# Two-layer trunk: gated recurrence, differential attention, and two convolutional FFNs

A Trainium2 kernel in Tile, and a series of changes to it. Each change is traced through the code, then its result is given.

The kernel streams weights in units of up to eight 128-column blocks, cuts each into a high and a low fp32r part, and accumulates three matmuls per block into PSUM tiles of tag "acc", except for two outputs that use the banks of one spare tile of tag "S". Activations are kept transposed as sixteen [128, 288] chunks, 32 sample columns followed by 256 prompt columns, also split into high and low parts. `Stream` holds deferred stages: each unit index first runs the stages due at it, then forces any stage its matmuls need, so evacuation, recurrence, softmax and norms interleave with the weight stream. Tags "S" (one slot of two banks) and "A" (two slots of one bank) serve gates, scores, transposes and sums in PSUM, and the pools `rgp`, `ffn0`, `attn` and `ffn1` take over the same SBUF in turn. Semaphores and slot hand-overs come from tracked tile accesses in the order in which the stages are issued.

## The inputs

The reference program's inputs, by name, type and shape:

~~~text
x_prompt: float32 [1, 256, 2048]
x_sample: float32 [1, 32, 2048]
state_rglru_conv: float32 [1, 1, 3, 2048]
state_rglru_h: float32 [1, 1, 2048]
cache_attn_k: float32 [1, 1, 256, 16, 128]
cache_attn_v: float32 [1, 1, 256, 8, 256]
state_ffn_conv: float32 [2, 1, 2, 11264]
rg_norm: float32 [1, 2048]
rg_w_in: float32 [1, 2048, 4096]
rg_conv_w: float32 [1, 4, 2048]
rg_conv_b: float32 [1, 2048]
rg_gate_w: float32 [1, 16, 128, 256]
rg_gate_b: float32 [1, 16, 256]
rg_log_lambda: float32 [1, 2048]
rg_w_out: float32 [1, 2048, 2048]
at_norm: float32 [1, 2048]
at_w_qkv: float32 [1, 2048, 6144]
at_lambda: float32 [1, 4, 128]
at_subln: float32 [1, 256]
at_w_out: float32 [1, 2048, 2048]
ffn_norm: float32 [2, 2048]
ffn_w_up: float32 [2, 2048, 11264]
ffn_conv_w: float32 [2, 3, 11264]
ffn_conv_b: float32 [2, 11264]
ffn_w_down: float32 [2, 5632, 2048]
final_norm: float32 [2048]
~~~

## The kernel

This version passes the check below.

~~~python
import math
from contextlib import ExitStack
import numpy as np
import concourse.bacc as bacc
import concourse.bass as bass
import concourse.tile as tile
from concourse import bass_utils, mybir
from concourse.masks import make_identity
F32 = mybir.dt.float32
F32R = mybir.dt.float32r
I32 = mybir.dt.int32
AF = mybir.ActivationFunctionType
OP = mybir.AluOpType
AX = mybir.AxisListType
P = 128
D = 2048
NS, NP = 32, 256
T = NS + NP
KC = D // P
DFF = 5632
NF = DFF // P
HALF = NF // 2
NH = 8
EPS = 1e-6
NEG = -1e30
LAM0 = 0.8 - 0.6 * math.exp(-0.3 * 1)
SCALE = 128.0 ** -0.5
REC_W = 296
REC_N = 292
REC_P = 36
UP_W = 292
UP_N = 290
UP_P = 34
RG_COLS = {}
FF_COLS = {}
def _cols(table, parts):
    off = 0
    for name, n in parts:
        table[name] = (off, n)
        off += n
    return off
N_RG = _cols(RG_COLS, [("norm", KC), ("cw", 4 * KC), ("cb", KC), ("gb", 2 * KC), ("ll", KC),
                       ("h0", KC), ("hist", 3 * KC), ("an", KC), ("sub", 2), ("fin", KC)])
N_FF = _cols(FF_COLS, [("n0", KC), ("n1", KC)]
             + [(f"{k}{l}", n * 2 * NF) for l in range(2) for k, n in (("w", 3), ("b", 1), ("h", 2))])
class Stream:
    def __init__(self):
        self.units = []
        self.pending = []
        self.done = set()
        self.seq = 0
    def at(self, due, fn):
        self.pending.append((due, self.seq, fn))
        self.seq += 1
    def chain(self, base, *stages):
        if stages:
            lag, fn = stages[0]
            def run():
                fn()
                self.chain(base, *stages[1:])
            self.at(base + lag, run)
    def run_due(self, now):
        while True:
            ready = [e for e in self.pending if e[0] <= now]
            if not ready:
                return
            e = min(ready, key=lambda a: (a[0], a[1]))
            self.pending.remove(e)
            e[2]()
    def force(self, keys):
        while any(k not in self.done for k in keys):
            e = min(self.pending, key=lambda a: (a[0], a[1]))
            self.pending.remove(e)
            e[2]()
def trunk(ctx, tc, d, prefetch=5, ahead=3):
    nc = tc.nc
    S = Stream()
    const = ctx.enter_context(tc.tile_pool(name="const", bufs=1))
    main = ctx.enter_context(tc.tile_pool(name="main", bufs=1))
    wpool = ctx.enter_context(tc.tile_pool(name="wpool", bufs=4))
    com = ctx.enter_context(tc.tile_pool(name="com", bufs=2))
    pacc = ctx.enter_context(tc.tile_pool(name="pacc", bufs=4, space=bass.MemoryType.PSUM))
    psS = ctx.enter_context(tc.tile_pool(name="psS", bufs=1, space=bass.MemoryType.PSUM))
    psA = ctx.enter_context(tc.tile_pool(name="psA", bufs=2, space=bass.MemoryType.PSUM))
    xx = [main.tile([P, 2 * T], F32, tag=f"x{c}", name=f"x{c}") for c in range(KC // 2)]
    x = [xx[c // 2][:, (c % 2) * T:(c % 2 + 1) * T] for c in range(KC)]
    xh = [main.tile([P, T], F32R, tag=f"xh{c}", name=f"xh{c}") for c in range(KC)]
    xl = [main.tile([P, T], F32R, tag=f"xl{c}", name=f"xl{c}") for c in range(KC)]
    Hh = [main.tile([P, T], F32R, tag=f"Hh{c}", name=f"Hh{c}") for c in range(KC)]
    Hl = [main.tile([P, T], F32R, tag=f"Hl{c}", name=f"Hl{c}") for c in range(KC)]
    crg = const.tile([P, N_RG], F32, tag="crg", name="crg")
    cff = const.tile([P, N_FF], F32, tag="cff", name="cff")
    ones = const.tile([P, P], F32, tag="ones", name="ones")
    ident = const.tile([P, P], F32, tag="ident", name="ident")
    lam = const.tile([P, 4], F32, tag="lam", name="lam")
    spc = const.tile([P, 5, KC], F32, tag="spc", name="spc")
    subc = const.tile([P, 2], F32, tag="subc", name="subc")
    st_conv = const.tile([P, KC, 2, 3], F32, tag="st_conv", name="st_conv")
    st_h = const.tile([P, KC, 2], F32, tag="st_h", name="st_h")
    st_ff = const.tile([P, 2 * NF, 2, 2], F32, tag="st_ff", name="st_ff")
    def rg(name, i, n=1):
        o = RG_COLS[name][0] + i
        return crg[:, o:o + n]
    def ff(name, i, n=1):
        o = FF_COLS[name][0] + i
        return cff[:, o:o + n]
    def r32(t):
        return t.bitcast(F32)
    def split(hi, lo, src):
        nc.scalar.activation(hi, src, AF.Copy)
        nc.vector.tensor_sub(lo, src, r32(hi))
    def norm_hi(c, gcol):
        nc.scalar.activation(xh[c], x[c], AF.Copy, scale=gcol)
    def norm_lo(c, gcol, key):
        nc.vector.scalar_tensor_tensor(xl[c], x[c], gcol, r32(xh[c]), op0=OP.mult, op1=OP.subtract)
        S.done.add((key, c))
    acc_box = {}
    def norm_sq(c, odd=False):
        sq = com.tile([P, T], F32, tag="sq", name="sq", bufs=4)
        nc.scalar.activation(sq, x[c], AF.Square)
        if c == 0:
            acc_box["a"] = com.tile([P, T], F32, tag="ssq", name="ssq", bufs=1)
            nc.gpsimd.tensor_copy(acc_box["a"], sq)
        elif odd:
            if c == 1:
                acc_box["b"] = rgp.tile([P, T], F32, tag="t", name="ssq1", bufs=4)
                nc.vector.tensor_copy(acc_box["b"], sq)
            else:
                nc.vector.tensor_add(acc_box["b"], acc_box["b"], sq)
        elif c == KC - 1:
            acc_box["b"] = sq
        else:
            nc.gpsimd.tensor_add(acc_box["a"], acc_box["a"], sq)
    def rsqrt_steps(total, n, tag):
        v = com.tile([P, T], F32, tag="nv", name="nv", bufs=1)
        z = com.tile([P, T], F32, tag="nz", name="nz", bufs=1)
        y = com.tile([P, T], F32, tag=tag, name=tag, bufs=1)
        def guess():
            nc.vector.tensor_scalar(v, total, 1.0 / n, EPS, op0=OP.mult, op1=OP.add)
            nc.vector.tensor_scalar(y.bitcast(I32), v.bitcast(I32), -0.5, float(0x5F3759DF),
                                    op0=OP.mult, op1=OP.add)
        def cubic():
            nc.vector.tensor_mul(z, y, y)
            nc.vector.tensor_mul(z, z, v)
            nc.vector.scalar_tensor_tensor(z, z, -10.0 / 3.0, z, op0=OP.add, op1=OP.mult)
            nc.vector.scalar_tensor_tensor(y, z, 5.0, y, op0=OP.add, op1=OP.mult)
        def newton():
            nc.vector.tensor_mul(z, y, y)
            nc.vector.scalar_tensor_tensor(z, z, -0.5 * (3.0 / 8.0) ** 3, v, op0=OP.mult, op1=OP.mult)
            nc.vector.scalar_tensor_tensor(y, z, 1.5 * 3.0 / 8.0, y, op0=OP.add, op1=OP.mult)
        return y, guess, cubic, newton
    rb_box = {}
    def norm_row(key):
        ps = psA.tile([P, 512], F32, tag="A", name="ssq_ps")
        nc.tensor.matmul(ps[:, :T], ones, acc_box["a"], start=True, stop=False)
        nc.tensor.matmul(ps[:, :T], ones, acc_box["b"], start=False, stop=True)
        rb_box["r"], *steps = rsqrt_steps(ps[:, :T], D, "rb")
        for f in steps:
            f()
        S.done.add((key, "r"))
    def evac_scaled(dst, ps, key):
        S.force([(key, "r")])
        nc.vector.tensor_mul(dst, ps, rb_box["r"][:, :ps.shape[-1]])
    def tile_units(src, m, k0, cuts, hi, lo, need, done, bank=None):
        st = {"ps": None, "bank": bank}
        out = []
        n = sum(cuts)
        a = 0
        for w in cuts:
            ks = list(range(a, a + w))
            out.append(dict(src=src[m, :, (k0 + a) * P:(k0 + a + w) * P], ks=ks, hi=hi, lo=lo, st=st,
                            first=a == 0, last=a + w == n, need=[need(k) for k in ks], done=done,
                            pre=None))
            a += w
        return out
    def phase(tiles, group):
        out = []
        head, rest = tiles[:group], tiles[group:]
        for i in range(max(len(t) for t in head)):
            for t in head:
                if i < len(t):
                    out.append(t[i])
        for t in rest:
            out += t
        S.units += out
        return out
    def residual_done(m, gcol, key, final, late=0):
        def done(i, ps):
            def s1():
                nc.vector.tensor_add(x[m], x[m], ps[:, :T])
                if final is None:
                    return
                if final:
                    norm_sq(m)
                    nc.scalar.activation(x[m], x[m], AF.Copy, scale=gcol)
                    S.done.add((key, m))
                    return
                if late == 0:
                    s2()
                else:
                    S.at(i + 1 + late, s2)
            def s2():
                norm_hi(m, gcol)
                norm_sq(m)
                S.at(i + 2 + late, lambda: norm_lo(m, gcol, key))
            S.at(i + 1, s1)
            if final is not None and m == KC - 1:
                S.at(i + 3, lambda: norm_row(key))
        return done
    rgp_cm = tc.tile_pool(name="rgp", bufs=2)
    rgp = rgp_cm.__enter__()
    pools = {"rg": (rgp_cm, rgp)}
    recbuf = [rgp.tile([P, REC_W], F32, tag=f"rec{i}", name=f"rec{i}", bufs=1) for i in range(2)]
    lamb = rgp.tile([P, 4, P], F32, tag="lamb", name="lamb", bufs=1)
    rgs = {}
    gws = {}
    def gate_weights_load(n):
        raw = rgp.tile([P, 256], F32, tag="gwr", name="gwr")
        nc.sync.dma_start(raw, d["w_gate"][n])
        gws[n] = raw
    def gate_weights_split(n):
        hi = rgp.tile([P, 256], F32R, tag="gwh", name="gwh")
        lo = rgp.tile([P, 256], F32R, tag="gwl", name="gwl")
        split(hi, lo, gws[n])
        gws[n] = (hi, lo)
    def rec_done(n):
        def done(i, ps):
            buf = recbuf[n % 2]
            e = rgs[n] = {}
            k = n % 2
            def s1():
                gate_weights_load(n)
                nc.gpsimd.tensor_copy(buf[:, 0:3], rg("hist", 3 * n, 3))
                S.force([("n0", "r")])
                rb = rb_box["r"]
                nc.vector.tensor_mul(buf[:, 3:35], ps[:, 0:NS], rb[:, 0:NS])
                nc.vector.tensor_mul(buf[:, 39:295], ps[:, NS:T], rb[:, NS:T])
                e["xc"] = rgp.tile([P, REC_N], F32, tag="xc", name="xc", bufs=4)
                nc.scalar.activation(e["xc"], buf[:, 0:REC_N], AF.Identity,
                                     scale=rg("cw", n), bias=rg("cb", n))
                nc.gpsimd.tensor_copy(st_conv[:, n, 0, :], buf[:, 292:295])
                nc.gpsimd.tensor_copy(st_conv[:, n, 1, :], buf[:, 32:35])
            def s2():
                for t in range(1, 4):
                    nc.vector.scalar_tensor_tensor(e["xc"], buf[:, t:t + REC_N], rg("cw", t * KC + n),
                                                   e["xc"], op0=OP.mult, op1=OP.add)
            def s3():
                e["h"] = rgp.tile([P, REC_N], F32R, tag="xch", name="xch")
                nc.scalar.activation(e["h"], e["xc"], AF.Copy)
                gate_weights_split(n)
            def s4():
                e["l"] = rgp.tile([P, REC_N], F32R, tag="xcl", name="xcl")
                nc.vector.tensor_sub(e["l"], e["xc"], r32(e["h"]))
            def s6():
                if k == 0:
                    gp = psS.tile([P, 2, 512], F32, tag="S", name="gate_ps")
                    e["gp"] = [gp[:, j, :REC_N] for j in range(2)]
                else:
                    e["gp"] = [psA.tile([P, 512], F32, tag="A", name="gate_ps")[:, :REC_N] for j in range(2)]
                wh, wl = gws[n]
                for j in range(2):
                    c0 = j * P
                    o = e["gp"][j]
                    nc.tensor.matmul(o, wh[:, c0:c0 + P], e["h"], start=True, stop=False)
                    nc.tensor.matmul(o, wh[:, c0:c0 + P], e["l"], start=False, stop=False)
                    nc.tensor.matmul(o, wl[:, c0:c0 + P], e["h"], start=False, stop=True)
            def s7():
                gp = e["gp"]
                r = rgp.tile([P, REC_N], F32, tag="r", name="r", bufs=2)
                e["i"] = rgp.tile([P, REC_N], F32, tag="ip", name="ip", bufs=4)
                nc.scalar.activation(r, gp[0], AF.Sigmoid, bias=rg("gb", 2 * n))
                nc.scalar.activation(e["i"], gp[1], AF.Sigmoid, bias=rg("gb", 2 * n + 1))
                e["t"] = rgp.tile([P, REC_N], F32, tag="t", name="t", bufs=4)
                nc.scalar.activation(e["t"], r, AF.Tanh, scale=spc[:, 0, n:n + 1])
                e["q"] = rgp.tile([P, REC_N], F32, tag="q", name="q", bufs=2)
                nc.scalar.activation(e["q"], e["t"], AF.Copy, bias=1.0)
                nc.gpsimd.tensor_mul(e["i"], e["i"], e["xc"])
            def s8():
                nc.vector.reciprocal(e["q"], e["q"])
                nc.gpsimd.tensor_mul(e["i"], e["i"], e["q"])
            def s9():
                e["a"] = rgp.tile([P, REC_N], F32, tag="a", name="a", bufs=4)
                nc.scalar.activation(e["a"], e["q"], AF.Copy, scale=2.0, bias=-1.0)
            w = (1, 2, 1, 1)[n] if n < 4 else 0
            stages = [(1, s1), (2, s2), (3, s3), (4, s4)]
            stages += [(t + w, f) for t, f in ((6, s6), (7, s7), (8, s8), (9, s9))]
            if k == 1:
                def s10():
                    for q in (n - 1, n):
                        u = rgs[q]
                        nc.scalar.activation(u["t"], u["t"], AF.Sqrt, scale=4.0)
                        nc.gpsimd.tensor_mul(u["i"], u["i"], u["t"])
                def s11(q):
                    def f():
                        u = rgs[q]
                        u["hs"] = rgp.tile([P, T], F32, tag="hs", name="hs", bufs=4)
                        nc.vector.tensor_tensor_scan(u["hs"][:, 0:NS], u["a"][:, 0:NS], u["i"][:, 0:NS],
                                                     rg("h0", q), op0=OP.mult, op1=OP.add)
                        nc.vector.tensor_tensor_scan(u["hs"][:, NS:T], u["a"][:, REC_P:REC_N],
                                                     u["i"][:, REC_P:REC_N], 0.0,
                                                     op0=OP.mult, op1=OP.add)
                        nc.gpsimd.tensor_copy(st_h[:, q, :], u["hs"][:, NS - 1:T:NP])
                        S.done.add(("hs", q))
                    return f
                stages += [(10 + w, s10), (11 + w, s11(n - 1)), (12 + w, s11(n))]
            S.chain(i + (1 if n < 2 else 0), *stages)
        return done
    def gate_done(n):
        def done(i, ps):
            e = {}
            k = n % 2
            def s1():
                e["y"] = rgp.tile([P, T], F32, tag="y", name="y", bufs=4)
                evac_scaled(e["y"], ps[:, :T], "n0")
            def s2():
                nc.scalar.activation(e["y"], e["y"], AF.Gelu_apprx_tanh)
            def s3():
                nc.gpsimd.tensor_mul(e["y"], e["y"], rgs[n]["hs"])
            def s4():
                nc.scalar.activation(Hh[n], e["y"], AF.Copy)
            def s5():
                nc.vector.tensor_sub(Hl[n], e["y"], r32(Hh[n]))
                S.done.add(("H0", n))
            w = 0 if k else 2
            S.at(i + 1, s1)
            S.at(i + 2 + w, s2)
            due = [i + 3 + w]
            def poll():
                if ("hs", n) in S.done:
                    s3()
                    S.chain(due[0], (1, s4), (2, s5))
                else:
                    due[0] += 1
                    S.at(due[0], poll)
            S.at(due[0], poll)
        return done
    ffx = {}
    def up_done(l, half, j, branch, pair):
        def done(i, ps):
            f = branch * NF + half * HALF + j
            key = f"n{2 * l + 1}"
            def s1():
                buf = pair.setdefault(("buf", branch), ffx["buf"][ffx["n"] % 3])
                ffx["n"] += 1
                nc.gpsimd.tensor_copy(buf[:, 0:2], ff(f"h{l}", 2 * f, 2))
                S.force([(key, "r")])
                rb = rb_box["r"]
                nc.vector.tensor_mul(buf[:, 2:34], ps[:, 0:NS], rb[:, 0:NS])
                nc.vector.tensor_mul(buf[:, 36:292], ps[:, NS:T], rb[:, NS:T])
                c = pair[branch] = ffx["pool"].tile([P, UP_N], F32, tag=f"c{branch}", name="c")
                nc.scalar.activation(c, buf[:, 0:UP_N], AF.Identity,
                                     scale=ff(f"w{l}", f), bias=ff(f"b{l}", f))
                nc.gpsimd.tensor_copy(st_ff[:, f, 0, :], buf[:, 290:292])
                nc.gpsimd.tensor_copy(st_ff[:, f, 1, :], buf[:, 32:34])
            def s2():
                c, buf = pair[branch], pair[("buf", branch)]
                for t in range(1, 3):
                    nc.vector.scalar_tensor_tensor(c, buf[:, t:t + UP_N], ff(f"w{l}", t * 2 * NF + f), c,
                                                   op0=OP.mult, op1=OP.add)
            def s3():
                nc.scalar.activation(pair[0], pair[0], AF.Gelu_apprx_tanh)
            def s3b():
                h = pair["h"] = ffx["pool"].tile([P, T], F32, tag="h", name="h")
                g, u = pair[0], pair[1]
                nc.vector.tensor_mul(h[:, 0:NS], g[:, 0:NS], u[:, 0:NS])
                nc.vector.tensor_mul(h[:, NS:T], g[:, UP_P:UP_N], u[:, UP_P:UP_N])
                nc.scalar.activation(ffx["h"][j], h, AF.Copy)
            def s4():
                nc.vector.tensor_sub(ffx["l"][j], pair["h"], r32(ffx["h"][j]))
                S.done.add((("up", l, half), j))
            if branch == 0:
                S.chain(i, (1, s1), (2, s2), (3, s3))
            else:
                S.chain(i, (1, s1), (2, s2), (3, s3b), (4, s4))
        return done
    at = {}
    def head_cache_load(h):
        p = at["pool"]
        kr = p.tile([P, 2, NP], F32, tag="kr", name="kr", bufs=1)
        vr = p.tile([P, 2, NP], F32, tag="vr", name="vr", bufs=1)
        nc.sync.dma_start(kr, d["cache_k"][h])
        nc.sync.dma_start(vr, d["cache_v"][h])
        at[("cr", h)] = (kr, vr)
    def head_cache_split(h, nm):
        p = at["pool"]
        w = T if nm == "k" else NP
        hi = p.tile([P, 2, w], F32R, tag=f"c{nm}h", name="ch", bufs=1)
        lo = p.tile([P, 2, w], F32R, tag=f"c{nm}l", name="cl", bufs=1)
        split(hi[:, :, 0:NP], lo[:, :, 0:NP], at[("cr", h)][nm == "v"])
        at[("c" + nm, h)] = (hi, lo)
    def qk_done(h, which, j):
        def done(i, ps):
            e = {}
            def s1():
                if which == "q" and j == 0:
                    head_cache_load(h)
                p = at["pool"]
                e["f"] = p.tile([P, T], F32, tag="qkf", name="qkf", bufs=3)
                evac_scaled(e["f"], ps[:, :T], "n2")
                e["h"] = p.tile([P, T], F32R, tag=f"{which}h{j}", name="qkh", bufs=1)
                nc.scalar.activation(e["h"], e["f"], AF.Copy)
            def s2():
                p = at["pool"]
                e["l"] = p.tile([P, T], F32R, tag=f"{which}l{j}", name="qkl", bufs=1)
                nc.vector.tensor_sub(e["l"], e["f"], r32(e["h"]))
                at[(which, h, j)] = (e["h"], e["l"])
                if which == "k":
                    ckh, ckl = at[("ck", h)]
                    nc.scalar.activation(ckh[:, j, NP:T], e["f"][:, 0:NS], AF.Copy)
                    nc.vector.tensor_sub(ckl[:, j, NP:T], e["f"][:, 0:NS], r32(ckh)[:, j, NP:T])
                if which == "q" and j == 1:
                    head_cache_split(h, "k")
            S.chain(i, (1, s1), (2, s2))
            if which == "k":
                S.at(i + 3, lambda: nc.sync.dma_start(d["o_k"][2 * h + j], e["f"]))
                if j == 1:
                    lags = (5, 6, 8, 11, 12) if h < NH - 1 else (4, 5, 6, 8, 9)
                    S.chain(i, *[(t, lambda f=f: f(h)) for t, f in
                                 zip(lags, (scores, softmax, combine, probs_t, probs_lo))])
                    S.at(i + 3, lambda: head_cache_split(h, "v"))
        return done
    def mm3(o, a, b, start=True, stop=True):
        (ah, al), (bh, bl) = a, b
        nc.tensor.matmul(o, ah, bh, start=start, stop=False)
        nc.tensor.matmul(o, ah, bl, start=False, stop=False)
        nc.tensor.matmul(o, al, bh, start=False, stop=stop)
    def cut(pair, *sl):
        return tuple(t[sl] for t in pair)
    def scores(h):
        al = slice(None)
        sp = psS.tile([P, 2, 512], F32, tag="S", name="sc_ps")
        at[("sp", h)] = sp
        at[("ss", h)] = []
        for j in range(2):
            q, k = at[("q", h, j)], at[("k", h, j)]
            mm3(sp[:, j, 0:128], cut(q, al, slice(32, 160)), cut(k, al, slice(32, 160)))
            mm3(sp[:, j, 128:384], cut(q, al, slice(160, 288)), cut(k, al, slice(32, 288)))
            ss = psA.tile([P, 512], F32, tag="A", name="ss_ps")
            ck = cut(at[("ck", h)], al, j)
            mm3(ss[:, 0:T], cut(q, al, slice(0, 128)), ck)
            at[("ss", h)].append(ss)
        nc.vector.memset(sp[0:64, :, 64:128], NEG)
        nc.vector.memset(sp[0:64, :, 320:384], NEG)
    def softmax(h):
        p = at["pool"]
        sp, ss = at[("sp", h)], at[("ss", h)]
        mx = p.tile([P, 6], F32, tag="mx", name="mx")
        sm = p.tile([P, 6], F32, tag="sm", name="sm")
        mxs = p.tile([P, 2], F32, tag="mxs", name="mxs")
        sms = p.tile([P, 2], F32, tag="sms", name="sms")
        nc.vector.tensor_reduce(mx[:, 0:2], sp[:, :, 0:128], axis=AX.X, op=OP.max)
        nc.vector.tensor_reduce(mx[:, 2:4], sp[:, :, 128:384], axis=AX.X, op=OP.max)
        nc.vector.tensor_scalar(mx[:, 0:4], mx[:, 0:4], -SCALE, None, op0=OP.mult)
        for j in range(2):
            nc.vector.tensor_reduce(mxs[0:NS, j:j + 1], ss[j][0:NS, 0:T], axis=AX.X, op=OP.max)
        nc.vector.tensor_scalar(mxs[0:NS], mxs[0:NS], -SCALE, None, op0=OP.mult)
        pp = p.tile([P, 2, 384], F32, tag="pp", name="pp", bufs=1)
        pps = p.tile([P, 2, T], F32, tag="pps", name="pps", bufs=1)
        for b, (lo, hi) in enumerate(((0, 128), (128, 384))):
            for j in range(2):
                c = 2 * b + j
                nc.scalar.activation(pp[:, j, lo:hi], sp[:, j, lo:hi], AF.Exp, scale=SCALE,
                                     bias=mx[:, c:c + 1], accum_out=sm[:, c:c + 1])
        for j in range(2):
            nc.scalar.activation(pps[0:NS, j, :], ss[j][0:NS, 0:T], AF.Exp, scale=SCALE,
                                 bias=mxs[0:NS, j:j + 1], accum_out=sms[0:NS, j:j + 1])
        at[("p", h)] = (pp, pps, sm, sms)
    def combine(h):
        pp, pps, sm, sms = at[("p", h)]
        nc.vector.reciprocal(sm[:, 0:4], sm[:, 0:4])
        nc.vector.reciprocal(sms[0:NS], sms[0:NS])
        for c in (1, 3):
            nc.vector.tensor_scalar(sm[:, c:c + 1], sm[:, c:c + 1], lam[:, 3:4], None, op0=OP.mult)
        nc.vector.tensor_scalar(sms[0:NS, 1:2], sms[0:NS, 1:2], lam[0:NS, 3:4], None, op0=OP.mult)
        for b, (lo, hi) in enumerate(((0, 128), (128, 384))):
            nc.vector.tensor_scalar(pp[:, 0, lo:hi], pp[:, 0, lo:hi], sm[:, 2 * b:2 * b + 1], None,
                                    op0=OP.mult)
            nc.vector.scalar_tensor_tensor(pp[:, 0, lo:hi], pp[:, 1, lo:hi], sm[:, 2 * b + 1:2 * b + 2],
                                           pp[:, 0, lo:hi], op0=OP.mult, op1=OP.add)
        nc.vector.tensor_scalar(pps[0:NS, 0, :], pps[0:NS, 0, :], sms[0:NS, 0:1], None, op0=OP.mult)
        nc.vector.scalar_tensor_tensor(pps[0:NS, 0, :], pps[0:NS, 1, :], sms[0:NS, 1:2],
                                       pps[0:NS, 0, :], op0=OP.mult, op1=OP.add)
    def probs_t(h):
        p = at["pool"]
        pp, pps = at[("p", h)][:2]
        tp = psA.tile([P, 512], F32, tag="A", name="pt_ps")
        for b in range(2):
            nc.tensor.transpose(tp[:, 32 * b:32 * b + 32], pps[0:NS, 0, 128 * b:128 * b + 128],
                                ident[0:NS, 0:NS])
        for b in range(3):
            nc.tensor.transpose(tp[:, 64 + 128 * b:192 + 128 * b], pp[:, 0, 128 * b:128 * b + 128], ident)
        nc.tensor.transpose(tp[0:NS, 448:480], pps[0:NS, 0, 256:288], ident[0:NS, 0:NS])
        hi = p.tile([P, 384], F32R, tag="pth", name="pth", bufs=1)
        lo = p.tile([P, 384], F32R, tag="ptl", name="ptl", bufs=1)
        sm = p.tile([P, 3, 2, NS], F32R, tag="pts", name="pts", bufs=1)
        two = tp[:, 0:64].rearrange("p (b t) -> p b t", b=2)
        nc.scalar.activation(hi, tp[:, 64:448], AF.Copy)
        nc.scalar.activation(sm[:, 0:2, 0, :], two, AF.Copy)
        nc.scalar.activation(sm[0:NS, 2, 0, :], tp[0:NS, 448:480], AF.Copy)
        at[("pt", h)] = (hi, lo, sm, two, tp)
    def probs_lo(h):
        hi, lo, sm, two, tp = at[("pt", h)]
        nc.vector.tensor_sub(lo, tp[:, 64:448], r32(hi))
        nc.vector.tensor_sub(sm[:, 0:2, 1, :], two, r32(sm)[:, 0:2, 0, :])
        nc.vector.tensor_sub(sm[0:NS, 2, 1, :], tp[0:NS, 448:480], r32(sm)[0:NS, 2, 0, :])
        S.done.add(("pt", h))
    def v_done(h, e_):
        def done(i, ps):
            def s1():
                f = at["pool"].tile([P, T], F32, tag="vf", name="vf")
                evac_scaled(f, ps[:, :T], "n2")
                at[("vf", h, e_)] = f
            def s2():
                p = at["pool"]
                tp = psS.tile([P, 2, 512], F32, tag="S", name="vt_ps")
                for z in range(2):
                    f = at[("vf", h, z)]
                    nc.tensor.transpose(tp[:, 0, 128 * z:128 * z + 128], f[:, 32:160], ident)
                    nc.tensor.transpose(tp[:, 0, 256 + 128 * z:384 + 128 * z], f[:, 160:288], ident)
                    nc.tensor.transpose(tp[0:NS, 1, 128 * z:128 * z + 128], f[:, 0:32], ident)
                vh, vl = (p.tile([P, 512], F32R, tag="vp" + z, name="vp", bufs=1) for z in "hl")
                sh, sl = (p.tile([P, 256], F32R, tag="vs" + z, name="vs", bufs=1) for z in "hl")
                nc.scalar.activation(vh, tp[:, 0, :], AF.Copy)
                nc.scalar.activation(sh[0:NS], tp[0:NS, 1, 0:256], AF.Copy)
                nc.vector.tensor_sub(vl, tp[:, 0, :], r32(vh))
                nc.vector.tensor_sub(sl[0:NS], tp[0:NS, 1, 0:256], r32(sh)[0:NS])
                at[("v", h)] = (vh, vl)
                at[("vs", h)] = (sh, sl)
            S.at(i + 1, s1)
            S.at(i + 3, lambda: nc.sync.dma_start(d["o_v"][2 * h + e_], at[("vf", h, e_)]))
            if e_ == 1:
                lags = (4, 9, 11) if h < NH - 1 else (2, 6, 7)
                S.chain(i, (lags[0], s2), (lags[1], lambda: av(h)), (lags[2], lambda: subln(h, i + lags[2])))
        return done
    def av(h):
        S.force([("pt", h)])
        p = at["pool"]
        pt = at[("pt", h)][:2]
        sm = at[("pt", h)][2]
        cv = at[("cv", h)]
        al = slice(None)
        at[("o", h)] = []
        sqs = []
        for e_ in range(2):
            c = slice(128 * e_, 128 * e_ + 128)
            o = psA.tile([P, 512], F32, tag="A", name="o_ps")
            v0 = cut(at[("v", h)], al, slice(128 * e_, 128 * e_ + 128))
            v1 = cut(at[("v", h)], al, slice(256 + 128 * e_, 384 + 128 * e_))
            vs = cut(at[("vs", h)], slice(0, NS), c)
            for b, (vh, vl) in enumerate((cut(cv, al, 0, c), cut(cv, al, 1, c), vs)):
                k = NS if b == 2 else P
                one = (vl, sm[0:k, b, 0, :], o[:, 0:32])
                both = (vh, sm[0:k, b].rearrange("p z t -> p (z t)"), o[:, 0:64])
                for n, (w, m, out) in enumerate((both, one) if b == 0 else (one, both)):
                    nc.tensor.matmul(out, w, m, start=b + n == 0, stop=b + n == 3)
            mm3(o[:, 64:320], v0, cut(pt, al, slice(0, 256)), stop=False)
            mm3(o[:, 192:320], v1, cut(pt, al, slice(256, 384)), start=False)
            os_ = p.tile([P, T], F32, tag="os", name="os")
            nc.scalar.activation(os_, o[:, 32:320], AF.Copy)
            nc.vector.tensor_add(os_[:, 0:NS], os_[:, 0:NS], o[:, 0:NS])
            at[("o", h)].append(os_)
        for e_ in range(2):
            sq = p.tile([P, T], F32, tag="osq", name="osq")
            nc.scalar.activation(sq, at[("o", h)][e_], AF.Square)
            sqs.append(sq)
        nc.gpsimd.tensor_add(sqs[0], sqs[0], sqs[1])
        at[("osq", h)] = sqs[0]
    def subln(h, now):
        ps = psA.tile([P, 512], F32, tag="A", name="osq_ps")
        nc.tensor.matmul(ps[:, :T], ones, at[("osq", h)], start=True, stop=True)
        r, *steps = rsqrt_steps(ps[:, :T], 256, "ro")
        def out():
            for e_ in range(2):
                nc.vector.scalar_tensor_tensor(at[("o", h)][e_], at[("o", h)][e_], subc[:, e_:e_ + 1], r,
                                               op0=OP.mult, op1=OP.mult)
                nc.scalar.activation(Hh[2 * h + e_], at[("o", h)][e_], AF.Copy)
        def out_lo():
            for e_ in range(2):
                c = 2 * h + e_
                nc.vector.tensor_sub(Hl[c], at[("o", h)][e_], r32(Hh[c]))
                S.done.add(("H1", c))
        steps += [out, out_lo]
        steps[0]()
        lags = (1, 2, 4, 5) if h < NH - 1 else (1, 2, 3, 4)
        S.chain(now, *zip(lags, steps[1:]))
    def need_of(key):
        return lambda k: (key, k)
    order = [("r", 0), ("r", 1), ("g", 0), ("g", 1), ("r", 2), ("r", 3)]
    for n in range(4, KC, 2):
        order += [("r", n), ("r", n + 1), ("g", n - 2), ("g", n - 1)]
    order += [("g", KC - 2), ("g", KC - 1)]
    tiles = [tile_units(d["w_in"], n + (KC if w == "r" else 0), 0, [8, 8] if n >= 2 else [2, 2, 4, 8],
                        xh, xl, need_of("n0"), rec_done(n) if w == "r" else gate_done(n))
             for w, n in order]
    phase(tiles, 4)
    def open_pool(name, old):
        def f():
            if old:
                cm = pools.pop(old)[0]
                cm.__exit__(None, None, None)
            cm = tc.tile_pool(name=name, bufs=2)
            pools[name] = (cm, cm.__enter__())
        return f
    phase([tile_units(d["w_rg_out"], m, 0, [8, 8], Hh, Hl, need_of("H0"),
                      residual_done(m, ff("n0", m), "n1", False)) for m in range(KC)], 4)
    def ffn(l, nkey_next, gnext, final, old):
        name = f"ffn{l}"
        def begin():
            open_pool(name, old)()
            p = pools[name][1]
            ffx["pool"] = p
            ffx["n"] = 0
            ffx["h"] = Hh + [p.tile([P, T], F32R, tag=f"Hh{c}", name="Hhx", bufs=1) for c in range(KC, HALF)]
            ffx["l"] = Hl + [p.tile([P, T], F32R, tag=f"Hl{c}", name="Hlx", bufs=1) for c in range(KC, HALF)]
            ffx["buf"] = [p.tile([P, UP_W], F32, tag=f"up{c}", name=f"up{c}", bufs=1) for c in range(3)]
            for b in ffx["buf"]:
                nc.gpsimd.memset(b[:, 34:36], 0.0)
        for half in range(2):
            tiles = []
            for j in range(HALF):
                pair = {}
                for br in range(2):
                    m = br * NF + half * HALF + j
                    tiles.append(tile_units(d[f"w_up{l}"], m, 0, [8, 8], xh, xl, need_of(f"n{2 * l + 1}"),
                                            up_done(l, half, j, br, pair)))
            us = phase(tiles, 4 if half == 0 else 1)
            if half == 0:
                us[0]["pre"] = begin
            hi, lo = LazyList(ffx, "h"), LazyList(ffx, "l")
            phase([tile_units(d[f"w_dn{l}"], m, half * HALF, [8, 7, 7], hi, lo, need_of(("up", l, half)),
                              residual_done(m, gnext(m), nkey_next, None if half == 0 else final))
                   for m in range(KC)], 4)
    class LazyList:
        def __init__(self, box, key):
            self.box, self.key = box, key
        def __getitem__(self, i):
            return self.box[self.key][i]
    ffn(0, "n2", lambda m: rg("an", m), False, "rg")
    def attn_begin():
        nc.scalar.dma_start(d["o_ffn0"], st_ff.rearrange("p f s r -> p (f s r)"))
        open_pool("attn", "ffn0")()
        at["pool"] = pools["attn"][1]
    tiles = []
    for h in range(NH):
        for w, base in (("q", 0), ("k", KC)):
            for j in range(2):
                tiles.append(tile_units(d["w_qkv"], base + 2 * h + j, 0, [8, 8], xh, xl, need_of("n2"),
                                        qk_done(h, w, j)))
        for e_ in range(2):
            tiles.append(tile_units(d["w_qkv"], 2 * KC + 2 * h + e_, 0, [8, 8], xh, xl, need_of("n2"),
                                    v_done(h, e_)))
    ua = phase(tiles, 4)
    ua[0]["pre"] = attn_begin
    phase([tile_units(d["w_at_out"], m, 0, [8, 4, 4] if m < 6 else [4, 4, 8] if m < 8 else [8, 8],
                      Hh, Hl, need_of("H1"),
                      residual_done(m, ff("n1", m), "n3", False, 5 + m if m < 6 else 0),
                      m - 4 if m in (4, 5) else None)
           for m in range(KC)], 6)
    ffn(1, "n4", lambda m: rg("fin", m), True, "attn")
    S.at(len(S.units) - 3 * KC + 8,
         lambda: nc.sync.dma_start(d["o_ffn1"], st_ff.rearrange("p f s r -> p (f s r)")))
    units = S.units
    def load(u, raw=None):
        n = len(u["ks"]) * P
        u["raw"] = raw or wpool.tile([P, 1024], F32, tag="wr", name="wr", bufs=4)
        nc.sync.dma_start(u["raw"][:, :n], u["src"])
    def cut_hi(u):
        n = len(u["ks"]) * P
        u["wh"] = wpool.tile([P, 1024], F32R, tag="wh", name="wh")
        nc.scalar.activation(u["wh"][:, :n], u["raw"][:, :n], AF.Copy)
    def cut_lo(u):
        n = len(u["ks"]) * P
        u["wl"] = wpool.tile([P, 1024], F32R, tag="wl", name="wl")
        nc.vector.tensor_sub(u["wl"][:, :n], u["raw"][:, :n], r32(u["wh"])[:, :n])
    def cutw(u):
        cut_hi(u)
        cut_lo(u)
    nc.vector.memset(ones, 1.0)
    for b in recbuf:
        nc.gpsimd.memset(b, 0.0)
    def load_x(a, b):
        for c in range(a, b):
            nc.sync.dma_start(x[c], d["x"][c // 2][:, (c % 2) * T:(c % 2 + 1) * T])
    def split_x(a, b):
        for c in range(a, b):
            norm_hi(c, rg("norm", c))
            norm_lo(c, rg("norm", c), "n0")
    def square_x(a, b):
        for c in range(a, b):
            norm_sq(c, odd=c % 2 == 1)
    def coef():
        l = rg("ll", 0, KC)
        o, e, s, s2, q = (spc[:, i, :] for i in range(5))
        nc.scalar.activation(e, l, AF.Abs)
        nc.scalar.activation(e, e, AF.Exp, scale=-1.0)
        nc.gpsimd.tensor_scalar(s, e, 2.0, None, op0=OP.add)
        nc.vector.reciprocal(s, s)
        nc.gpsimd.tensor_mul(s, s, e)
        nc.gpsimd.tensor_mul(s2, s, s)
        nc.gpsimd.memset(q, 1.0 / 17)
        for k in range(7, -1, -1):
            nc.gpsimd.tensor_mul(q, q, s2)
            nc.gpsimd.tensor_scalar(q, q, 1.0 / (2 * k + 1), None, op0=OP.add)
        nc.gpsimd.tensor_mul(q, q, s)
        nc.gpsimd.tensor_scalar(q, q, 8.0, None, op0=OP.mult)
        nc.gpsimd.tensor_scalar(o, l, -4.0, 0.0, op0=OP.mult, op1=OP.max)
        nc.gpsimd.tensor_add(o, o, q)
    nc.sync.dma_start(crg, d["p_rg"])
    for i in range(12):
        tag = "hs" if i < 4 else "y"
        load(units[i], rgp.tile([P, T], F32, tag=tag, name="w0", bufs=4) if i < 8 else None)
        if i in (0, 4, 8):
            load_x(i // 2, max(i, 2))
    load_x(8, KC)
    make_identity(nc, ident)
    cutw(units[0])
    split_x(0, 2)
    for u in units[1:4]:
        cutw(u)
    coef()
    def side_loads():
        nc.sync.dma_start(cff, d["p_ff"])
        nc.sync.dma_start(lamb, d["p_lam"].partition_broadcast(P))
    def lam_setup():
        pr = lamb[:, 0:4:2, :]
        nc.vector.tensor_mul(pr, lamb[:, 0:4:2, :], lamb[:, 1:4:2, :])
        nc.vector.tensor_reduce(lam[:, 0:2], pr, axis=AX.X, op=OP.add)
        nc.scalar.activation(lam[:, 0:2], lam[:, 0:2], AF.Exp)
        nc.vector.tensor_sub(lam[:, 2:3], lam[:, 1:2], lam[:, 0:1])
        nc.vector.tensor_scalar(lam[:, 3:4], lam[:, 2:3], -LAM0, None, op0=OP.add)
        nc.vector.tensor_scalar(subc, rg("sub", 0, 2), 1.0 - LAM0, None, op0=OP.mult)
    for t, c, n in ((1, 2, 2), (3, 4, 2), (5, 6, 2), (7, 8, 4), (8, 12, 4)):
        S.at(t, lambda c=c, n=n: split_x(c, c + n))
    for t, c, n in ((9, 0, 4), (10, 4, 4), (11, 8, 4), (12, 12, 4)):
        S.at(t, lambda c=c, n=n: square_x(c, c + n))
    S.at(14, lambda: norm_row("n0"))
    S.at(24, side_loads)
    S.at(40, lam_setup)
    def rg_states():
        nc.scalar.dma_start(d["o_conv"], st_conv.rearrange("p c s r -> p (c s r)"))
        nc.scalar.dma_start(d["o_h"], st_h.rearrange("p c s -> p (c s)"))
    S.at(72 + 14, rg_states)
    spare = {}
    dma_ptr, cut_ptr = 12, 4
    for i, u in enumerate(units):
        while dma_ptr < len(units) and dma_ptr <= i + prefetch:
            load(units[dma_ptr])
            dma_ptr += 1
        cuts = units[cut_ptr:i + ahead + 1]
        cut_ptr += len(cuts)
        for c in cuts:
            cut_hi(c)
        S.run_due(i)
        for c in cuts:
            cut_lo(c)
        if u["pre"]:
            u["pre"]()
        S.force(u["need"])
        if u["first"]:
            bank = u["st"]["bank"]
            if bank is None:
                u["st"]["ps"] = pacc.tile([P, 512], F32, tag="acc", name="acc")
            else:
                if bank == 0:
                    spare["ps"] = psS.tile([P, 2, 512], F32, tag="S", name="spare")
                u["st"]["ps"] = spare["ps"][:, bank, :]
        ps = u["st"]["ps"]
        nk = len(u["ks"])
        for z, k in enumerate(u["ks"]):
            o = ps[:, :T]
            wh, wl = u["wh"][:, z * P:(z + 1) * P], u["wl"][:, z * P:(z + 1) * P]
            h, lo = u["hi"][k], u["lo"][k]
            nc.tensor.matmul(o, wh, h, start=u["first"] and z == 0, stop=False)
            nc.tensor.matmul(o, wh, lo, start=False, stop=False)
            nc.tensor.matmul(o, wl, h, start=False, stop=u["last"] and z == nk - 1)
        if u["last"]:
            u["done"](i, ps)
    S.run_due(10 ** 9)
    rb = rb_box["r"]
    for c in range(KC):
        eng = nc.gpsimd if c in (1, 4, 7, 10, 13) else nc.vector
        eng.tensor_mul(x[c], x[c], rb)
        if c < 2:
            nc.sync.dma_start(d["y"][0][:, c * T:(c + 1) * T], x[c])
        elif c % 2:
            nc.sync.dma_start(d["y"][c // 2], xx[c // 2])
    for cm, _ in list(pools.values())[::-1]:
        cm.__exit__(None, None, None)
def build(arrays, outs):
    nc = bacc.Bacc("TRN2", target_bir_lowering=False, num_devices=1)
    d = {}
    for k, a in arrays.items():
        d[k] = nc.dram_tensor(k, a.shape, mybir.dt.from_np(a.dtype), kind="ExternalInput").ap()
    for k, s in outs.items():
        d[k] = nc.dram_tensor(k, s, F32, kind="ExternalOutput").ap()
    with tile.TileContext(nc) as tc, ExitStack() as ctx:
        with tc.manual_schedule():
            trunk(ctx, tc, d)
    nc.finalize()
    return nc
def vec(a):
    a = a.reshape(-1, a.shape[-1] // P, P)
    return a.transpose(2, 0, 1).reshape(P, -1)
def rows(a):
    a = a.reshape(a.shape[0], -1, P)
    return a.transpose(2, 1, 0).reshape(P, -1)
def weight(a):
    k, m = a.shape
    return np.ascontiguousarray(
        a.reshape(k // P, P, m // P, P).transpose(2, 1, 0, 3)).reshape(m // P, P, k)
def kernel(x_prompt, x_sample, state_rglru_conv, state_rglru_h, cache_attn_k, cache_attn_v,
           state_ffn_conv, rg_norm, rg_w_in, rg_conv_w, rg_conv_b, rg_gate_w, rg_gate_b,
           rg_log_lambda, rg_w_out, at_norm, at_w_qkv, at_lambda, at_subln, at_w_out,
           ffn_norm, ffn_w_up, ffn_conv_w, ffn_conv_b, ffn_w_down, final_norm):
    g = {k: np.asarray(v) for k, v in locals().items()}
    a = {}
    xt = np.concatenate([g["x_sample"][0], g["x_prompt"][0]], axis=0)
    a["x"] = np.ascontiguousarray(xt.T.reshape(KC // 2, 2, P, T).transpose(0, 2, 1, 3)).reshape(KC // 2, P, 2 * T)
    a["p_rg"] = np.ascontiguousarray(np.concatenate([
        vec(g["rg_norm"]), vec(g["rg_conv_w"][0]), vec(g["rg_conv_b"]),
        rows(g["rg_gate_b"][0].reshape(KC, 2, P).transpose(1, 0, 2).reshape(2, D)),
        vec(g["rg_log_lambda"]), vec(g["state_rglru_h"][0]), rows(g["state_rglru_conv"][0, 0]),
        vec(g["at_norm"]), vec(g["at_subln"]), vec(g["final_norm"][None])], axis=1))
    parts = [vec(g["ffn_norm"][0:1]), vec(g["ffn_norm"][1:2])]
    for l in range(2):
        parts += [vec(g["ffn_conv_w"][l]), vec(g["ffn_conv_b"][l:l + 1]), rows(g["state_ffn_conv"][l, 0])]
    a["p_ff"] = np.ascontiguousarray(np.concatenate(parts, axis=1))
    a["p_lam"] = np.ascontiguousarray(g["at_lambda"][0])
    a["w_gate"] = np.ascontiguousarray(g["rg_gate_w"][0])
    a["w_in"] = weight(g["rg_w_in"][0])
    a["w_rg_out"] = weight(g["rg_w_out"][0])
    a["w_qkv"] = weight(g["at_w_qkv"][0])
    a["w_at_out"] = weight(g["at_w_out"][0])
    for l in range(2):
        a[f"w_up{l}"] = weight(g["ffn_w_up"][l])
        a[f"w_dn{l}"] = weight(g["ffn_w_down"][l])
    a["cache_k"] = np.ascontiguousarray(
        g["cache_attn_k"][0, 0].reshape(NP, NH, 2, P).transpose(1, 3, 2, 0))
    a["cache_v"] = np.ascontiguousarray(
        g["cache_attn_v"][0, 0].reshape(2, P, NH, 256).transpose(2, 1, 0, 3))
    outs = {"y": (KC // 2, P, 2 * T), "o_conv": (P, KC * 6), "o_h": (P, KC * 2), "o_k": (2 * NH, P, T),
            "o_v": (2 * NH, P, T), "o_ffn0": (P, 8 * NF), "o_ffn1": (P, 8 * NF)}
    nc = build(a, outs)
    res = bass_utils.run_bass_kernel_spmd(nc, [a], core_ids=[0]).results[0]
    r = {k: np.asarray(res[k]) for k in outs}
    y = r["y"].reshape(KC // 2, P, 2, T).transpose(0, 2, 1, 3).reshape(D, T).T
    conv = r["o_conv"].reshape(P, KC, 2, 3).transpose(2, 3, 1, 0).reshape(2, 1, 1, 3, D)
    hst = r["o_h"].reshape(P, KC, 2).transpose(2, 1, 0).reshape(2, 1, 1, D)
    k = r["o_k"].reshape(D, T).T
    v = r["o_v"].reshape(D, T).T
    fc = np.stack([r[f"o_ffn{l}"].reshape(P, 2 * NF, 2, 2).transpose(2, 3, 1, 0).reshape(2, 2, 2 * DFF)
                   for l in range(2)])
    c = np.ascontiguousarray
    return (c(y[NS:][None]), c(y[:NS][None]),
            c(conv[0]), c(hst[1]), c(k[NS:].reshape(1, 1, NP, 2 * NH, P)),
            c(v[NS:].reshape(1, 1, NP, NH, 256)), c(fc[:, 0][:, None]),
            c(conv[1]), c(hst[0]), c(k[:NS].reshape(1, 1, NS, 2 * NH, P)),
            c(v[:NS].reshape(1, 1, NS, NH, 256)), c(fc[:, 1][:, None]))
~~~

## The check

Each version is built for the chip and then run in the instruction-level simulator with its race detector on. The run must end, and the outputs must be finite and agree with the reference within bounds. A version can fail by a data race (a PSUM bank conflict among them), a semaphore race, a deadlock, NaN or inf, wrong values, a read of memory that it has not written, or a refusal by the build. The simulator fills memory that was never written with NaN and refuses most reads of bytes that still belong to an earlier tile. Tile gives a tile its slot at its first write; tiles of one tag take their slots in the order in which the code first writes them, while other ready work may be reordered; a deadlock over slots is found when the kernel is built.

## Change 1, to the kernel above

~~~diff
--- before.py
+++ after.py
@@ -383,11 +383,14 @@
         at[("cr", h)] = (kr, vr)
     def head_cache_split(h, nm):
         p = at["pool"]
-        w = T if nm == "k" else NP
-        hi = p.tile([P, 2, w], F32R, tag=f"c{nm}h", name="ch", bufs=1)
-        lo = p.tile([P, 2, w], F32R, tag=f"c{nm}l", name="cl", bufs=1)
-        split(hi[:, :, 0:NP], lo[:, :, 0:NP], at[("cr", h)][nm == "v"])
-        at[("c" + nm, h)] = (hi, lo)
+        if nm == "v":
+            cv = at[("cv", h)] = p.tile([P, 2, 2, NP], F32R, tag="cv", name="cv", bufs=1)
+            split(cv[:, :, 0, :], cv[:, :, 1, :], at[("cr", h)][1])
+            return
+        hi = p.tile([P, 2, T], F32R, tag="ckh", name="ch", bufs=1)
+        lo = p.tile([P, 2, T], F32R, tag="ckl", name="cl", bufs=1)
+        split(hi[:, :, 0:NP], lo[:, :, 0:NP], at[("cr", h)][0])
+        at[("ck", h)] = (hi, lo)
     def qk_done(h, which, j):
         def done(i, ps):
             e = {}
@@ -492,7 +495,7 @@
         nc.tensor.transpose(tp[0:NS, 448:480], pps[0:NS, 0, 256:288], ident[0:NS, 0:NS])
         hi = p.tile([P, 384], F32R, tag="pth", name="pth", bufs=1)
         lo = p.tile([P, 384], F32R, tag="ptl", name="ptl", bufs=1)
-        sm = p.tile([P, 3, 2, NS], F32R, tag="pts", name="pts", bufs=1)
+        sm = at["pts"]
         two = tp[:, 0:64].rearrange("p (b t) -> p b t", b=2)
         nc.scalar.activation(hi, tp[:, 64:448], AF.Copy)
         nc.scalar.activation(sm[:, 0:2, 0, :], two, AF.Copy)
@@ -503,6 +506,7 @@
         nc.vector.tensor_sub(lo, tp[:, 64:448], r32(hi))
         nc.vector.tensor_sub(sm[:, 0:2, 1, :], two, r32(sm)[:, 0:2, 0, :])
         nc.vector.tensor_sub(sm[0:NS, 2, 1, :], tp[0:NS, 448:480], r32(sm)[0:NS, 2, 0, :])
+        nc.gpsimd.memset(r32(sm)[0:NS, 3], 0.0)
         S.done.add(("pt", h))
     def v_done(h, e_):
         def done(i, ps):
@@ -519,13 +523,13 @@
                     nc.tensor.transpose(tp[:, 0, 256 + 128 * z:384 + 128 * z], f[:, 160:288], ident)
                     nc.tensor.transpose(tp[0:NS, 1, 128 * z:128 * z + 128], f[:, 0:32], ident)
                 vh, vl = (p.tile([P, 512], F32R, tag="vp" + z, name="vp", bufs=1) for z in "hl")
-                sh, sl = (p.tile([P, 256], F32R, tag="vs" + z, name="vs", bufs=1) for z in "hl")
+                vs = p.tile([P, 512], F32R, tag="vs", name="vs", bufs=1)
                 nc.scalar.activation(vh, tp[:, 0, :], AF.Copy)
-                nc.scalar.activation(sh[0:NS], tp[0:NS, 1, 0:256], AF.Copy)
+                nc.scalar.activation(vs[0:NS, 0:256], tp[0:NS, 1, 0:256], AF.Copy)
                 nc.vector.tensor_sub(vl, tp[:, 0, :], r32(vh))
-                nc.vector.tensor_sub(sl[0:NS], tp[0:NS, 1, 0:256], r32(sh)[0:NS])
+                nc.vector.tensor_sub(vs[0:NS, 256:512], tp[0:NS, 1, 0:256], r32(vs)[0:NS, 0:256])
                 at[("v", h)] = (vh, vl)
-                at[("vs", h)] = (sh, sl)
+                at[("vs", h)] = vs
             S.at(i + 1, s1)
             S.at(i + 3, lambda: nc.sync.dma_start(d["o_v"][2 * h + e_], at[("vf", h, e_)]))
             if e_ == 1:
@@ -541,20 +545,29 @@
         al = slice(None)
         at[("o", h)] = []
         sqs = []
+        if h < NH - 1:
+            sp = psS.tile([P, 2, 512], F32, tag="S", name="os_ps")[:, 0, :]
+        else:
+            sp = psA.tile([P, 512], F32, tag="A", name="os_ps")
+        for b in range(3):
+            k = NS if b == 2 else P
+            w = sm[0:k, b:b + 2].rearrange("p b z t -> p (b z t)")
+            m = at[("vs", h)][0:k] if b == 2 else cv[:, b].rearrange("p z e -> p (z e)")
+            nc.tensor.matmul(sp, w, m, start=b == 0, stop=b == 2)
+        half = p.tile([P, 256], F32, tag="osh", name="osh", bufs=1)
+        nc.scalar.activation(half[0:64], sp[0:64, 256:512], AF.Copy)
+        nc.vector.tensor_add(half[0:64], half[0:64], sp[0:64, 0:256])
+        os_ps = []
         for e_ in range(2):
-            c = slice(128 * e_, 128 * e_ + 128)
             o = psA.tile([P, 512], F32, tag="A", name="o_ps")
             v0 = cut(at[("v", h)], al, slice(128 * e_, 128 * e_ + 128))
             v1 = cut(at[("v", h)], al, slice(256 + 128 * e_, 384 + 128 * e_))
-            vs = cut(at[("vs", h)], slice(0, NS), c)
-            for b, (vh, vl) in enumerate((cut(cv, al, 0, c), cut(cv, al, 1, c), vs)):
-                k = NS if b == 2 else P
-                one = (vl, sm[0:k, b, 0, :], o[:, 0:32])
-                both = (vh, sm[0:k, b].rearrange("p z t -> p (z t)"), o[:, 0:64])
-                for n, (w, m, out) in enumerate((both, one) if b == 0 else (one, both)):
-                    nc.tensor.matmul(out, w, m, start=b + n == 0, stop=b + n == 3)
             mm3(o[:, 64:320], v0, cut(pt, al, slice(0, 256)), stop=False)
             mm3(o[:, 192:320], v1, cut(pt, al, slice(256, 384)), start=False)
+            os_ps.append(o)
+        for e_ in range(2):
+            o = os_ps[e_]
+            nc.tensor.transpose(o[:, 0:64], half[0:64, 128 * e_:128 * e_ + 128], ident[0:64, 0:64])
             os_ = p.tile([P, T], F32, tag="os", name="os")
             nc.scalar.activation(os_, o[:, 32:320], AF.Copy)
             nc.vector.tensor_add(os_[:, 0:NS], os_[:, 0:NS], o[:, 0:NS])
@@ -640,6 +653,8 @@
         nc.scalar.dma_start(d["o_ffn0"], st_ff.rearrange("p f s r -> p (f s r)"))
         open_pool("attn", "ffn0")()
         at["pool"] = pools["attn"][1]
+        at["pts"] = at["pool"].tile([P, 4, 2, NS], F32R, tag="pts", name="pts", bufs=1)
+        nc.gpsimd.memset(r32(at["pts"])[:, 2:4], 0.0)
     tiles = []
     for h in range(NH):
         for w, base in (("q", 0), ("k", KC)):
~~~

The change computes the sample rows' value product in `av` with slices of a persistent `at["pts"]` as the stationary operand, accumulating into a new `os_ps` tile, then transposes the sum into each `o`. Two things are to be checked: whether every byte of `sm[0:k, b:b + 2]` is written before its matmul reads it, and whether the tiles of tags "S" and "A" obtain slots without a circular wait.

`attn_begin` clears blocks 2 and 3 of `at["pts"]` on all 128 partitions. `probs_t` and `probs_lo` write both halves of blocks 0 and 1 on all partitions and of block 2 on partitions 0 to 31, and `nc.gpsimd.memset(r32(sm)[0:NS, 3], 0.0)` covers block 3 there. The matmuls read blocks 0–1 and 1–2 on 128 partitions and 2–3 on 32. Partitions 32 to 127 of block 2 keep their zeros, since the tile is never replaced, so every byte is written.

Count units from the first of `w_qkv`. For heads 0 to 6 the one slot of "S" goes to `sc_ps` at 12h+12, `vt_ps` at 12h+15, `os_ps` at 12h+20, then the next `sc_ps`. Each tile's readers are issued before the next first write. The two `o` tiles, now live together, take both slots of "A", whose earlier readers are all issued by 12h+19.

Head 7's `av` runs at 101, after `spare` is written at 100, but takes tag "A". The first `o` follows `pt_ps`, read by `probs_lo` at 100. The second `o` waits for the add into `half`, which needs only a scalar copy and three matmuls already issued. No circle forms.

Verdict: it passes the check.

Result: the version passed the check.

## Change 2, on top of change 1

~~~diff
--- before.py
+++ after.py
@@ -495,7 +495,7 @@
         nc.tensor.transpose(tp[0:NS, 448:480], pps[0:NS, 0, 256:288], ident[0:NS, 0:NS])
         hi = p.tile([P, 384], F32R, tag="pth", name="pth", bufs=1)
         lo = p.tile([P, 384], F32R, tag="ptl", name="ptl", bufs=1)
-        sm = at["pts"]
+        sm = p.tile([P, 4, 2, NS], F32R, tag="pts", name="pts", bufs=1)
         two = tp[:, 0:64].rearrange("p (b t) -> p b t", b=2)
         nc.scalar.activation(hi, tp[:, 64:448], AF.Copy)
         nc.scalar.activation(sm[:, 0:2, 0, :], two, AF.Copy)
@@ -653,8 +653,6 @@
         nc.scalar.dma_start(d["o_ffn0"], st_ff.rearrange("p f s r -> p (f s r)"))
         open_pool("attn", "ffn0")()
         at["pool"] = pools["attn"][1]
-        at["pts"] = at["pool"].tile([P, 4, 2, NS], F32R, tag="pts", name="pts", bufs=1)
-        nc.gpsimd.memset(r32(at["pts"])[:, 2:4], 0.0)
     tiles = []
     for h in range(NH):
         for w, base in (("q", 0), ("k", KC)):
~~~

The change allocates `sm` in `probs_t` for each head and removes the tile `at["pts"]` and its memset from `attn_begin`. Two things are to be checked: whether partitions `NS` to `P` of block 2 of `sm` are written before `av` reads `sm[0:k, b:b + 2]`, and whether a head's `sm` keeps the slot of tag "pts" until its last matmul has read it.

`probs_t` writes `sm[:, 0:2, 0, :]` and `sm[0:NS, 2, 0, :]`. `probs_lo` writes the matching low halves and clears `sm[0:NS, 3]`. That fills blocks 0 and 1 on 128 partitions, but blocks 2 and 3 on partitions 0 to 31 only. In `av`, `b == 0` reads blocks 0–1, all written. With `b == 1`, `k` is 128 and `w` takes blocks 1–2, so partitions 32 to 127 of block 2 are read, 256 bytes each, with no writer in this tile. The attn pool lies in SBUF that `rgp` and `ffn0` used before it, so these bytes still belong to a tile of a closed pool. Head 0's second matmul is the first to read them.

Tag "pts" has one slot, released after its tile's last access. Counting from the first `w_qkv` unit, `av(h)` reads at 12h+20 and the next `probs_t` writes at 12h+30, or 99 for head 7 against 92. The slot is therefore kept long enough.

The unwritten read remains and the simulator refuses it. On a chip these columns would fill only output partitions 64 to 127, which `half[0:64]` never takes.

Verdict: it reads memory that it has not written, or goes out of bounds.

Result: the version read memory that it had not written, or went out of bounds.

~~~text
RuntimeError: Attempt to read data for sbuf tensor pts_14266 (id: 1742) accessed memory that's potentially conflicting with
  - q_3090 (line 275, 
~~~

## Change 3, on top of change 1

~~~diff
--- before.py
+++ after.py
@@ -506,7 +506,6 @@
         nc.vector.tensor_sub(lo, tp[:, 64:448], r32(hi))
         nc.vector.tensor_sub(sm[:, 0:2, 1, :], two, r32(sm)[:, 0:2, 0, :])
         nc.vector.tensor_sub(sm[0:NS, 2, 1, :], tp[0:NS, 448:480], r32(sm)[0:NS, 2, 0, :])
-        nc.gpsimd.memset(r32(sm)[0:NS, 3], 0.0)
         S.done.add(("pt", h))
     def v_done(h, e_):
         def done(i, ps):
~~~

The change removes from `probs_lo` the per-head memset of `sm[0:NS, 3]`, leaving the one in `attn_begin`. Two things are to be checked: whether block 3 of `at["pts"]` holds written, finite values whenever `av` reads it for any head, and whether the next head's writes to `sm` in `probs_t` and `probs_lo` stay ordered after the matmuls in `av` that read it.

Block 3 has one remaining writer, `nc.gpsimd.memset(r32(at["pts"])[:, 2:4], 0.0)` in `attn_begin`, which runs before the first attention unit. `probs_t` and `probs_lo` write only `sm[:, 0:2, ...]` and `sm[0:NS, 2, ...]`. Since `sm = at["pts"]` names one tile for all eight heads, its slot passes to no other tile while the pool is open, and block 3 stays 0.0. `av` reads block 3 only at `b == 2`, on partitions 0 to 31, so each head reads written, finite zeros. The dependency on the memset is tracked through the tile, which orders the matmul after it.

Count units from the first of `w_qkv`. The three matmuls of `av(h)` that read `sm` are issued at 12h+20 for heads 0 to 6. The next head's `probs_t` is issued at 12h+30 and `probs_lo` at 12h+31; for head 7 these are 99 and 100, against `av(6)` at 92. The two scalar copies and two vector subtractions into `sm` overlap bytes those matmuls read, in the same tile, so each is ordered after them by a tracked write-after-read dependency. The removed line was another such writer, and the other accesses keep their own tracked dependencies.

Verdict: it passes the check.

Result: the version passed the check.
